# A change to a kernel

A Trainium2 kernel in raw Bass. Each change is traced through the code before it is run; then its result is given, and at the end why.

## The inputs

From the reference program:

~~~python
D_MODEL = 1024
BATCH = 1
SEQ = 512
DEPTH = 2
N_MIXERS = 2
EXPAND = 2
D_INNER = EXPAND * D_MODEL
EPS = 1e-6
GLA_HEADS = 4
GLA_KEY_DIM = D_MODEL // 2
GLA_DK = GLA_KEY_DIM // GLA_HEADS
GLA_DV = D_INNER // GLA_HEADS
GLA_GATE_RANK = 16
GLA_GATE_TAU = 16.0
GLA_CHUNK = 64
GLA_IN = 2 * GLA_KEY_DIM + 2 * D_INNER + GLA_GATE_RANK
S5_GROUP = 16
S5_GROUPS = D_INNER // S5_GROUP
S5_STATE = 64
S5_DT_MIN = 1e-3
S5_DT_MAX = 1e-1
S5_IN = 2 * D_INNER
N_GLA = (DEPTH + 1) // 2
N_S5 = DEPTH // 2
DEPTH_2 = 1
N_META = 16
ROPE_THETA = 10000.0
BLOCK_Q = 128
MLA_HEADS = 8
MLA_Q_RANK = 256
MLA_KV_RANK = 128
MLA_NOPE_DIM = 64
MLA_ROPE_DIM = 32
MLA_QK_DIM = MLA_NOPE_DIM + MLA_ROPE_DIM
MLA_V_DIM = 64
DSA_HEADS = 8
DSA_HEAD_DIM = 64
IDX_HEADS = 8
IDX_DIM = 64
TOPK_MAX = 256
MIX_WIDTH = MLA_HEADS * MLA_V_DIM + DSA_HEADS * DSA_HEAD_DIM
C_IN = sum(IN_SIZES)
D_FF_RAW = -(-8 * D_MODEL // 3)
D_FF = -(-D_FF_RAW // 256) * 256
_drawn_inputs = setup_inputs
def setup_inputs(seed=0):
    out = dict(first_inputs(seed))
    for name, value in second_inputs(seed + 1).items():
        if name != "x":
            out[name + "_2"] = value
    return out
def setup_inputs(seed=0):
    import zlib
    import numpy as np
    out = dict(_drawn_inputs(seed))
    spreads = {}
    factors = {'gla_norm': 3.199,
     'gla_head_gain': 5.782,
     's5_norm': 8.0,
     's5_lam_re': 8.0,
     's5_log_dt': 2.708,
     's5_b_re': 3.427,
     's5_b_im': 3.424,
     's5_c_re': 3.442,
     's5_c_im': 3.415,
     's5_b_glu': 8.0,
     'final_norm': 3.691,
     'attn_norm_g_2': 3.568,
     'mla_q_norm_g_2': 8.0,
     'mla_kv_norm_g_2': 8.0,
     'ffn_norm_g_2': 3.735,
     'final_norm_g_2': 2.783}
    for name, (base, spread) in spreads.items():
        noise = np.random.default_rng([zlib.crc32(name.encode()), seed]).standard_normal(out[name].shape)
        drawn = base * np.exp(spread * noise) if base else spread * noise
        out[name] = __import__('jax').numpy.asarray(drawn.astype(out[name].dtype))
    for name, factor in factors.items():
        out[name] = (out[name] * factor).astype(out[name].dtype)
    return out
~~~

## The kernel

This version passes the check below. Parts that the changes do not touch are left out, as marked.

~~~python
import math
from contextlib import ExitStack
import numpy as np
import concourse.bass as bass
from concourse import mybir
F32 = mybir.dt.float32
I32 = mybir.dt.int32
U32 = mybir.dt.uint32
F32R = mybir.dt.float32r
ALU = mybir.AluOpType
ACT = mybir.ActivationFunctionType
AX_X = mybir.AxisListType.X
P = 128
T = 512
D = 1024
KD = D // P
EPS = 1e-6
GH, GDK, GDV, GCH, GRANK, GTAU = 4, 128, 512, 64, 16, 16.0
DI = 2 * D
KI = DI // P
G_Q, G_K, G_V, G_Z, G_R = 0, 512, 1024, 3072, 5120
NPAIR = T // P
NCH = T // GCH
SG, SGRP, SP_ = 128, 16, 64
TB = 8
NB = T // TB
NB1 = NB + 1
# ... lines 28 to 36 stand in the diff
TPAD = 640
MH, MQR, MKR, MNOPE, MROPE, MV = 8, 256, 128, 64, 32, 64
MQK = MNOPE + MROPE
DH, DHD = 8, 64
TOPK = 128
# ... lines 42 to 53 left out
PV_GLA, PV_BG, PV_HG, PV_S5, PV_BGLU, PV_DS, PV_FIN, PV_ATT, PV_GQ, PV_GKV, PV_FFN, PV_FIN2, PV_N = \
# ... lines 55 to 93 left out
        self.t, self.loads, self.slot = t, loads, t % 2
class Plan:
    def __init__(self):
        self.loads, self.tiles, self.last_use, self.value = [], {}, [], []
        self.n, self.count = 0, [0] * NSLOT
        self.size = []
    def load(self, *parts):
        n = len(self.loads)
        self.size.append(max(at + int(np.prod(shape)) for _, at, shape, *_ in parts))
        self.loads.append(parts)
        self.count[n % NSLOT] += 16 * len(parts)
        self.value.append(self.count[n % NSLOT])
        self.last_use.append(None)
        return n
# ... lines 108 to 114 left out
def build(nc, a, out):
    w1 = a["gla_w_in"][0].rearrange("(k p) m -> p k m", p=P)
    wo1 = a["gla_w_out"][0].rearrange("(k p) m -> p k m", p=P)
    w2 = a["s5_w_in"][0].rearrange("(k p) m -> p k m", p=P)
    wg2 = a["s5_w_glu"][0].rearrange("(k p) m -> p k m", p=P)
# ... lines 120 to 127 left out
    plan = Plan()
    def pairs(stage, w, c0, n):
        for m in range(0, n, 2):
            ld = plan.load((w[:, :, c0 + m * P:c0 + (m + 2) * P], 0, (KD, 2 * P)))
            plan.tile(stage, ld)
            plan.tile(stage, ld)
    def singles(stage, w, n):
        for m in range(n):
            plan.tile(stage, plan.load((w[:, :, m * P:(m + 1) * P], 0, (KI, P))))
    def token_major(stage, w, c0, n, tiles):
        for m in range(n):
            lds = [plan.load((w[:, 4 * j:4 * j + 4, c0 + m * T:c0 + (m + 1) * T], 0, (4, T))) for j in range(2)]
            for _ in range(tiles):
                plan.tile(stage, *lds)
    pairs("gla_q", w1, G_Q, 4)
    pairs("gla_k", w1, G_K, 4)
    plan.tile("gla_r", plan.load((w1[:, :, G_R + GRANK - P:G_R + GRANK], 0, (KD, P))))
    token_major("gla_v", w1, G_V, 4, 2)
    pairs("gla_z", w1, G_Z, KI)
    singles("gla_out", wo1, KD)
# ... lines 148 to 167 stand in the diff
    plan.tile("ckv", ld)
    plan.tile("kr", ld)
    pairs("qs", w3, A_QS, 4)
    pairs("ks", w3, A_KS, 4)
    pairs("qi", w3, A_QI, 4)
    ld = plan.load((w3[:, :, A_KI:A_WI], 0, (KD, P), slice(0, 64)), (w3[:, :, A_KI:A_WI], 0, (KD, P), slice(64, P)),
                   (w3[:, :, A_WI:A_END], KD * P, (KD, 8)))
    plan.tile("ki", ld)
    plan.tile("wi", ld)
    token_major("vs", w3, A_VS, 1, 3)
    ld = plan.load((wuq, 0, (2, MH * MQK)))
    for _ in range(MH):
        plan.tile("uq", ld)
    ld = plan.load((wukv, 0, (MH * P,)))
    for _ in range(MH):
        plan.tile("ukn", ld)
    for _ in range(3):
        plan.tile("ukvv", ld)
    pairs("attn_out", wo3, 0, KD)
    for m in range(KF):
        ld = plan.load((wga[:, :, m * P:(m + 1) * P], 0, (KD, P)), (wup[:, :, m * P:(m + 1) * P], KD * P, (KD, P)))
        plan.tile("ffn_up", ld)
    for m in range(KD):
        plan.tile("ffn_down", *[plan.load((wdn[:, 11 * j:11 * j + 11, m * P:(m + 1) * P], 0, (11, P))) for j in range(2)])
    tiles = plan.tiles
# ... lines 193 to 199 left out
    SPLITS, VALS, split_at, val_at = {}, {}, 0, 0
    for name, k, counted in (("gla", KD, 1), ("gla2", KD, 1), ("o", KI, 1), ("s5", KD, 1), ("g", KI, 0), ("z", KI, 1),
                             ("attn", KD, 1), ("cq", 2, 1), ("ckv", 1, 1), ("oa", KD, 0), ("ffn", KD, 1), ("h", KF, 0)):
        SPLITS[name] = (split_at, k)
# ... lines 204 to 213 left out
    with ExitStack() as ctx:
# ... lines 215 to 219 left out
        def place(name, shape, at=None, dt=F32):
            size = int(np.prod(shape[1:])) * 4
            off = (top[0] if at is None else at) + 31 & -32
            t = nc.alloc_sbuf_tensor_at(name, list(shape), dt, offset=off)
            if at is None:
                top[0] = off + size
            ends.append(off + size)
            return t, off + size
# ... lines 228 to 231 left out
        ring_lo, _ = place("ring_lo", [P, NSLOT, SLOT], ring_off, F32R)
# ... lines 233 to 235 left out
        pv = keep("pv", [P, PV_N])
        pvr_off = top[0] + 31 & -32
        pvr = keep("pvr", [P, 2 * P])
        sq = keep("sq", [P, 2, T2])
        rsc = keep("rsc", [P, 8])
        rs1 = keep("rs1", [P, T])
# ... lines 242 to 245 left out
        XT = keep("XT", [P, KD, T])
        lo = top[0] + 31 & -32
        K1 = 1024
        HTh, _ = place("HTh", [P, KD, T], lo, F32R)
        HTl, _ = place("HTl", [P, KD, T], lo + 16 * K1, F32R)
        QG, _ = place("QG", [P, GH, T], lo + 32 * K1)
        KG, _ = place("KG", [P, GH, T], lo + 40 * K1)
        LA, _ = place("LA", [P, GH, T], lo + 48 * K1)
        ATT = LA
        KE, _ = place("KE", [P, NPAIR, GH * GDK], lo + 56 * K1)
        V, _ = place("V", [P, NPAIR, DI], lo + 64 * K1)
        xtok, _ = place("xtok", [P, NPAIR, D], lo + 64 * K1)
# ... lines 258 to 265 left out
        S, _ = place("S", [P, 3, GH * GDV], lo)
        O, _ = place("O", [P, KI, T], lo + 96 * K1)
        Ol, _ = place("Ol", [P, KI, T], lo + 96 * K1, F32R)
        Oh, _ = place("Oh", [P, KI, T], lo + 64 * K1, F32R)
        HT2h, _ = place("HT2h", [P, KD, T], lo + 32 * K1, F32R)
        HT2l, _ = place("HT2l", [P, KD, T], lo + 48 * K1, F32R)
        SZ, _ = place("SZ", [P, 2, T], lo)
        gmask, o = place("gmask", [P, T], lo + 128 * K1)
        dec, _ = place("dec", [P, GH, NCH], o)
# ... lines 275 to 284 left out
        r8f8, _ = place("r8f8", [P, 2, P], pvr_off)
# ... lines 286 to 294 left out
        U, _ = place("U", [P, KI, T], lo + 64 * K1)
        HT5h, _ = place("HT5h", [P, KD, T], lo + 96 * K1, F32R)
        HT5l, _ = place("HT5l", [P, KD, T], lo + 112 * K1, F32R)
        def factor_at(name, off):
            return place(name, [P, BG, TB * SGRP], off)[0]
        KM = [factor_at(f"KM{p_}", xt_off + 4 * K1 * p_) for p_ in range(2)]
        W1 = [factor_at("W10", lo), factor_at("W11", lo + 4 * K1), factor_at("W12", xt_off + 8 * K1)]
        M, o = place("M", [P, BG, NB1], xt_off + 12 * K1)
        assert o <= lo
        Bn = [factor_at(f"Bn{p_}", lo + (8 + 4 * p_) * K1) for p_ in range(2)]
        w_tmp = factor_at("w_tmp", lo + 16 * K1)
        WB = factor_at("WB", lo + 20 * K1)
        b_tmp = factor_at("b_tmp", lo + 26 * K1)
        M_tmp, _ = place("M_tmp", [P, BG, NB1], lo + 128 * K1)
        YB, YIN = sq[:, 0, 0:T], sq[:, 1, 0:T]
        SZ5 = [rs1[:, 0:T], ssq[:, 0:T]]
# ... lines 311 to 317 stand in the diff
        U2h, o = place("U2h", [P, KD, TPAD], o, F32R)
        U2l, att_lo = place("U2l", [P, KD, TPAD], o, F32R)
        o = u2_lo
        Km, o = place("Km", [P, MH, T2], o)
        Qm, o = place("Qm", [P, MH, T], o)
        PB, o = place("PB", [P, 3, TPAD], o)
        assert o <= att_lo
        OAh, _ = place("OAh", [P, KD, T], u2_lo, F32R)
        o = att_lo
        Vm, o = place("Vm", [P, 5, MH * MV], o)
        MT, _ = place("MT", [P, D], att_lo)
# ... lines 329 to 342 left out
        OAl, _ = place("OAl", [P, KD, T], oa_lo, F32R)
# ... lines 344 to 346 left out
        CK, _ = place("CK", [P, T2], o)
# ... lines 348 to 353 left out
        U3h, _ = place("U3h", [P, KD, T], xt_off, F32R)
        U3l, o = place("U3l", [P, KD, T], u2_lo, F32R)
        HF, _ = place("HF", [P, KF, T], o)
# ... lines 357 to 361 left out
        PS = ctx.enter_context(nc.psum_tensor("PS", [P, 4, 512], F32))
        PA = ctx.enter_context(nc.psum_tensor("PA", [P, 4, 512], F32))
        def sem(name):
            return ctx.enter_context(nc.semaphore(name))
        landed = [sem(f"landed{i}") for i in range(NSLOT)]
        tile_done = sem("tile_done")
        slot_free = [sem("slot_free0"), sem("slot_free1")]
        con_in, pv_in, x_in, wg_in, out_done = sem("con_in"), sem("pv_in"), sem("x_in"), sem("wg_in"), sem("out_done")
        pv_ps, pv_sb = sem("pv_ps"), sem("pv_sb")
        rs_ps = sem("rs_ps")
        squares_summed, half_used = sem("squares_summed"), sem("half_used")
        whi_ready, wlo_ready = sem("whi_ready"), sem("wlo_ready")
        val_ready, xhi_ready, xlo_ready = sem("val_ready"), sem("xhi_ready"), sem("xlo_ready")
        xT_ps, xT_sb = sem("xT_ps"), sem("xT_sb")
        sq_ready, sq_used, std_ready, rstd_ready, normed = (
            sem("sq_ready"), sem("sq_used"), sem("std_ready"), sem("rstd_ready"), sem("normed"))
        act_chain, dve_chain, pool_chain = sem("act_chain"), sem("dve_chain"), sem("pool_chain")
        wg_zero, gate_ps, gate_ev, gl_ready, la_ready, ex_ready, de_ready, kx_ready, qkg_ready, ke_ready = (
            sem("wg_zero"), sem("gate_ps"), sem("gate_ev"), sem("gl_ready"), sem("la_ready"), sem("ex_ready"),
            sem("de_ready"), sem("kx_ready"), sem("qkg_ready"), sem("ke_ready"))
        keT_ps, keT_sb, att_ps, att_sb, kv_ps, S_ready, o_ps, o_sb = (
            sem("keT_ps"), sem("keT_sb"), sem("att_ps"), sem("att_sb"), sem("kv_ps"), sem("S_ready"), sem("o_ps"), sem("o_sb"))
        par_in, gx_ready, tp_ready, pt_ps, pt_sb, pw_ready, sin_ready = (
            sem("par_in"), sem("gx_ready"), sem("tp_ready"), sem("pt_ps"), sem("pt_sb"), sem("pw_ready"), sem("sin_ready"))
        u_out = [sem(f"u_out{i}") for i in range(4)]
# ... lines 387 to 392 stand in the diff
            sem("km_ready"), sem("v_ps"), sem("m_ready"), sem("y_ps"), sem("y_sb"))
        frac_ready, rot_ready, dk_ready, rot_used, yd_ready, gelu_done = (
            sem("frac_ready"), sem("rot_ready"), sem("dk_ready"), sem("rot_used"), sem("yd_ready"), sem("gelu_done"))
        ident = con[:, C_ID:C_ID + P]
        ones = con[:, C_ONE:C_ONE + P]
        def read_out(eng, tile):
            eng.wait_ge(slot_free[tile.slot], tile.t // 2 + 1)
        mt_in, mt_ps, mt_sb, rt_in, pad_zero = sem("mt_in"), sem("mt_ps"), sem("mt_sb"), sem("rt_in"), sem("pad_zero")
        ro_ps, ro_read, roped, kr_copied, pb_zero = sem("ro_ps"), sem("ro_read"), sem("roped"), sem("kr_copied"), sem("pb_zero")
        score_ps, score_free, relu_ready, acc_used, max_ready, exp_ready, rsum_ready, p_ready = (
            sem("score_ps"), [sem("score_free0"), sem("score_free1")], sem("relu_ready"), sem("acc_used"), sem("max_ready"),
            sem("exp_ready"), sem("rsum_ready"), sem("p_ready"))
        pT_ps, pT_sb, pv_out_ps, oa_ready = sem("pT_ps"), sem("pT_sb"), sem("pv_out_ps"), sem("oa_ready")
        silu_ready, ot_ps, ot_sb = sem("silu_ready"), sem("ot_ps"), sem("ot_sb")
# ... lines 407 to 411 left out
        def split(ap, i):
# ... lines 413 to 433 left out
        def selection_rounds(kind, i, h):
            if kind == "mla":
                return i, 2 if i == 0 or h < 2 else 1
            return i + 1, {4: 1, 5: 1, 6: 2, 7: 2}.get(h, 0) if i + 1 < NPAIR else 0
        for i in range(NPAIR):
# ... lines 439 to 444 stand in the diff
        TWO_PI = 6.283185
        def by_block(ap):
            return ap.rearrange("p (n s) -> p s n", s=TB)
        def sn(ap):
# ... lines 449 to 453 left out
        def parts_view(n, shape, at=0):
            return slot_view(n, shape, at, ring_hi), slot_view(n, shape, at, ring_lo)
        def both(pair, *index):
            return tuple(x[index] for x in pair)
        WIDE = [name for name in NORMS if NORMS[name][2] >= 4]
        def summed(name, i):
            return sum(NORMS[other][2] - 2 for other in WIDE[:WIDE.index(name)]) + max(i, 1)
# ... lines 461 to 465 left out
        def scale_rows(width):
            return PA[:, 0:2, :].rearrange("p a b -> p (a b)")[:, 0:width]
        def low_parts(eng, n):
            if n in DVE_LOADS:
# ... lines 470 to 477 stand in the diff
                eng.wait_ge(xlo_ready, sum(SPLITS[name]))
            else:
                eng.wait_ge(normed, PLAIN[name] + NORMS[name][2])
        KV_ORDER = [(c, h) for tt in range(NPAIR) for h in range(GH) for c in (2 * tt, 2 * tt + 1) if c < NCH - 1]
        KV_COUNT = {ch: n + 1 for n, ch in enumerate(KV_ORDER)}
        def halves(ap, width):
            return ap.rearrange("p (h n) -> p h n", h=2)
        def pe_program(pe):
            def weights_in(n):
                low_parts(pe, n)
            def open_tile(tile):
                weights_in(tile.loads[0])
                if tile.t >= 2:
                    pe.wait_ge(slot_free[tile.slot], tile.t // 2)
# ... lines 492 to 495 left out
            def feature_tile(tile, weights, rhs, nk, width=T, rows=P, split=None):
                open_tile(tile)
                for k in range(nk):
                    if split:
                        pe.wait_ge(xlo_ready, SPLITS[split][0] + k + 1)
                    w, x = weights(k), rhs(k)
                    if width == T:
                        m = product(PS[0:rows, 2 * tile.slot, 0:T], w, x, k == 0, k == nk - 1)
                    else:
                        for h in range(2):
                            m = product(PS[0:rows, 2 * tile.slot + h, 0:HALF], w, tuple(y[:, h * HALF:(h + 1) * HALF] for y in x),
                                        k == 0, k == nk - 1)
                m.then_inc(tile_done, 1)
            def pair_stage(stage, rhs, width=T, split=None, then=None):
                first = tiles[stage][:2] if split else []
                for tile in first:
                    open_tile(tile)
                for k in range(KD if split else 0):
                    pe.wait_ge(xlo_ready, SPLITS[split][0] + k + 1)
                    for i, tile in enumerate(first):
# ... lines 516 to 518 left out
                        if k == KD - 1:
                            m.then_inc(tile_done, 1)
# ... lines 521 to 527 left out
            def single_stage(stage, rhs, split=None):
                for i, tile in enumerate(tiles[stage]):
                    w = parts_view(tile.loads[0], (KI, P))
                    feature_tile(tile, lambda k: both(w, slice(None), k), rhs, KI, split=split if i == 0 else None)
# ... lines 532 to 534 left out
            def token_stage(stage, x, ntiles):
                for i, tile in enumerate(tiles[stage]):
                    first = 2 * (i % ((ntiles + 1) // 2))
# ... lines 538 to 577 left out
            pe.transpose(PS[:, 0, 0:PV_N], pvr[0:PV_N, 0:P], con[0:PV_N, C_ID:C_ID + PV_N]).then_inc(pv_ps, 1)
# ... lines 579 to 638 left out
                            m = pe.matmul(dst[:, r], S[:, (c - 1) % 3, es], QG[:, h, c * GCH:(c + 1) * GCH],
                                          start=False, stop=c == 2 * tt + 1)
                    m.then_inc(o_ps, 1)
                    no += 1
            pair_stage("gla_z", lambda k: both((HT2h, HT2l), slice(None), k), split="gla2",
# ... lines 644 to 656 stand in the diff
                pe.wait_ge(small_in[b % 2], 16 * 7 * (b // 2 + 1))
                if b > 0:
                    pe.wait_ge(cz_sb, b)
                pe.transpose(PS[:, 3, 0:P], CN[:, b % 2, 0:P], ident)
                pe.transpose(PS[:, 3, P:2 * P], CN[:, b % 2, SP_:SP_ + P], ident).then_inc(c_ps, 1)
            def b_to_rows(b, h):
# ... lines 663 to 665 left out
                for g in range(4):
                    ins = pe.transpose(PS[:, 1, g * P:(g + 1) * P], Bn[b % 2][:, 4 * h + g, :], ident)
# ... lines 668 to 694 left out
            first = tiles["s5_u"][:S5_FIRST]
            open_tile(first[0])
            open_tile(first[1])
            w = parts_view(first[0].loads[0], (KD, 2 * P))
            for k in range(KD):
                pe.wait_ge(xlo_ready, SPLITS["s5"][0] + k + 1)
                for i in range(2):
                    ins = product(PS[:, 2 * first[i].slot, 0:T], both(w, slice(None), k, slice(i * P, (i + 1) * P)),
                                  both((HT5h, HT5l), slice(None), k), k == 0, k == KD - 1)
                    if k == KD - 1:
# ... lines 705 to 728 stand in the diff
                if len(beside) > 1:
                    dense(*beside[1], 0, 3)
                if b + 1 < NBATCH:
                    inside(b + 1)
                if len(beside) > 1:
                    dense(*beside[1], 3, 6)
# ... lines 735 to 743 stand in the diff
            for k in range(KD):
                m = pe.transpose(PA[:, 2, k * NM:(k + 1) * NM], MT[0:NM, k * P:(k + 1) * P], con[0:NM, C_ID:C_ID + NM])
            m.then_inc(mt_ps, 1)
            norm("attn", T2)
            U2 = (U2h, U2l)
            def queries(k):
                return both(U2, slice(None), k, slice(NM, T2))
            def keyed(k):
                return both(U2, slice(None), k, slice(0, T2))
            pair_stage("cq", queries, split="attn")
            w = parts_view(tiles["ckv"][0].loads[0], (KD, A_QS - A_CKV))
# ... lines 755 to 786 left out
            m.then_inc(tile_done, 1)
# ... lines 788 to 791 left out
            pe.wait_ge(xlo_ready, sum(SPLITS["cq"]))
# ... lines 793 to 797 left out
            pe.wait_ge(xlo_ready, sum(SPLITS["ckv"]))
# ... lines 799 to 803 left out
            for i, tile in enumerate(tiles["ukvv"]):
# ... lines 805 to 808 left out
                m.then_inc(tile_done, 1)
# ... lines 810 to 823 left out
            def with_values(m):
                kind, i, h = ATT_UNITS[m]
# ... lines 826 to 889 left out
        def act_program(act):
            chain = [0]
            def link(ins):
                chain[0] += 1
                ins.then_inc(act_chain, 1)
                act.wait_ge(act_chain, chain[0])
# ... lines 896 to 928 left out
            def split_weights(upto):
                while done[0] <= min(upto, len(plan.loads) - 1):
                    n = done[0]
                    done[0] += 1
                    act.wait_ge(landed[n % NSLOT], plan.value[n])
                    act.activation(ring_hi[:, n % NSLOT, 0:plan.size[n]], ring[:, n % NSLOT, 0:plan.size[n]], ACT.Copy)\
                        .then_inc(whi_ready, 1)
            def high(name, i, src, dst):
                if name in VALS:
                    act.wait_ge(val_ready, VALS[name] + i + 1)
                act.activation(dst, src, ACT.Copy).then_inc(xhi_ready, 1)
# ... lines 940 to 985 left out
            def value(i):
                tile = tiles["gla_v"][i]
                split_weights(tile.loads[-1] + 1)
                act.wait_ge(tile_done, tile.t + 1)
                tt = (i % 2) * 2
                act.activation(V[:, tt:tt + 2, (i // 2) * T:(i // 2 + 1) * T], PS[:, 2 * tile.slot:2 * tile.slot + 2, :], ACT.Copy)\
                    .then_inc(slot_free[tile.slot], 1)
# ... lines 993 to 995 left out
            for h in range(GH):
# ... lines 997 to 1003 left out
                act.activation(la_e[:], la_e[:], ACT.Ln, bias=con[:, C_ONE:C_ONE + 1]).then_inc(gl_ready, 1)
# ... lines 1005 to 1026 left out
            for tt in range(NPAIR):
                for h in range(GH):
                    act.wait_ge(o_ps, n + 1)
                    act.activation(O[:, 4 * h:4 * h + 4, tt * P:(tt + 1) * P],
                                   PA[:, 2 + n % 2, :].rearrange("p (e c) -> p e c", e=4), ACT.Copy).then_inc(o_sb, 1)
# ... lines 1032 to 1035 left out
            for i, tile in enumerate(tiles["gla_z"]):
# ... lines 1037 to 1040 left out
                if i >= 2:
                    act.wait_ge(val_ready, VALS["o"] + i - 1)
                act.wait_ge(tile_done, tile.t + 1)
                act.activation(SZ[:, i % 2, :], PS[:, 2 * tile.slot, :], ACT.Silu).then_inc(slot_free[tile.slot], 1)
                if i > 0:
                    high("o", i - 1, O[:, i - 1, :], Oh[:, i - 1, :])
            high("o", KI - 1, O[:, KI - 1, :], Oh[:, KI - 1, :])
            output_squares("gla_out", "s5", lambda k: XT[:, k, :])
            for i in range(KD):
                high("s5", i, sq[:, i % 2, 0:T], HT5h[:, i, :])
            def u_tile(m):
                tile = tiles["s5_u"][m]
                act.wait_ge(tile_done, tile.t + 1)
                act.activation(U[:, m, :], PS[:, 2 * tile.slot, :], ACT.Copy).then_inc(slot_free[tile.slot], 1)
                read_out(act, tile)
# ... lines 1056 to 1071 stand in the diff
                    act.wait_ge(w_ready, b - 1)
                act.activation(CZ[:, b % 2, :], PS[:, 3, 0:2 * P], ACT.Copy).then_inc(cz_sb, 1)
            def rotations_of(b):
                act.wait_ge(frac_ready, b + 1)
                act.activation(rot_s[:], rot_c[:], ACT.Sin, scale=sg2pi[:, 0:1]).then_inc(rot_ready, 1)
                act.wait_ge(rot_ready, 2 * b + 1)
                link(act.activation(rot_c[:], rot_c[:], ACT.Abs))
                act.activation(rot_c[:], rot_c[:], ACT.Sin, scale=-TWO_PI, bias=con[:, C_HPI:C_HPI + 1]).then_inc(rot_ready, 1)
                if b > 0:
                    act.wait_ge(m_ready, b)
                act.activation(dk[:, :, 1:NB1], r8f8[:, 0, b * BG:(b + 1) * BG].unsqueeze(2).broadcast_to([P, BG, NB]), ACT.Copy)\
                    .then_inc(dk_ready, 1)
            def b_rows(b, h):
# ... lines 1085 to 1087 left out
                act.activation(WB[:, 4 * h:4 * h + 4, :], PS[:, 1, :].rearrange("p (g m) -> p g m", g=4), ACT.Copy).then_inc(wb_sb, 1)
# ... lines 1089 to 1098 left out
            def outputs_of(b):
# ... lines 1100 to 1102 left out
                act.activation(YB, PA[:, 0, :], ACT.Copy).then_inc(y_sb, 1)
# ... lines 1104 to 1107 left out
            def gelu(b):
                act.wait_ge(yd_ready, b + 1)
                act.activation(U[:, b, :], U[:, b, :], ACT.Gelu_apprx_tanh).then_inc(gelu_done, 1)
            split_weights(S5_LOAD + 2)
            u_tile(0)
            u_tile(1)
            columns(0)
            columns(1)
            u_tile(2)
            b_rows(0, 0)
            b_rows(0, 1)
            u_tile(3)
            rotations_of(0)
            masked(0)
# ... lines 1122 to 1162 stand in the diff
            output_squares("s5_out", "fin", lambda k: XT[:, k, :])
            act.wait_ge(mt_ps, 1)
            act.activation(X2[:, :, 0:NM], PA[:, 2, 0:KD * NM].rearrange("p (k m) -> p k m", k=KD), ACT.Copy).then_inc(mt_sb, 1)
            act.wait_ge(mt_sb, 1)
            for i in range(KD):
# ... lines 1168 to 1171 left out
            def wide(tile, dst, rows=slice(0, P)):
                split_weights(tile.loads[-1] + 1)
                act.wait_ge(tile_done, tile.t + 1)
                act.activation(dst.rearrange("p (h n) -> p h n", h=2), PS[rows, 2 * tile.slot:2 * tile.slot + 2, 0:HALF], ACT.Copy)\
                    .then_inc(slot_free[tile.slot], 1)
# ... lines 1177 to 1196 left out
            act.wait_ge(tile_done, tile.t + 1)
            act.activation(WI[:], PS[:, 2 * tile.slot, 0:NPAIR * 8].rearrange("p (i h) -> p i h", i=NPAIR), ACT.Copy, scale=8 ** -0.5)\
                .then_inc(slot_free[tile.slot], 1)
            def values(stage, dst):
                for i, tile in enumerate(tiles[stage]):
                    split_weights(tile.loads[-1] + 1)
                    act.wait_ge(tile_done, tile.t + 1)
                    nb = 2 if i < 2 else 1
                    act.activation(dst[:, 2 * i:2 * i + nb, :], PS[:, 2 * tile.slot:2 * tile.slot + nb, :], ACT.Copy)\
                        .then_inc(slot_free[tile.slot], 1)
# ... lines 1207 to 1265 left out
        def dve_program(dve):
            chain = [0]
            def link(ins):
                chain[0] += 1
                ins.then_inc(dve_chain, 1)
                dve.wait_ge(dve_chain, chain[0])
            def low(name, i, src, hi, lo_):
                dve.wait_ge(xhi_ready, SPLITS[name][0] + i + 1)
                dve.tensor_tensor(lo_, src, hi.bitcast(F32), ALU.subtract).then_inc(xlo_ready, 1)
# ... lines 1275 to 1467 left out
            for i in range(KD + 1):
                if i < KD:
                    if i >= 2:
                        dve.wait_ge(xlo_ready, SPLITS["s5"][0] + i - 1)
                    stt(out=sn(sq[:, i % 2, 0:T]), in0=by_block(XT[:, i, :]), scalar=pv[:, PV_S5 + i:PV_S5 + i + 1],
                        in1=by_block(scale_rows(T)), op0=ALU.mult, op1=ALU.mult).then_inc(val_ready, 1)
# ... lines 1474 to 1485 left out
            def b_factors(b):
# ... lines 1487 to 1494 left out
                tt(Bn[p][:], Bn[p][:], b_tmp[:], ALU.add).then_inc(bf_ready, 1)
# ... lines 1496 to 1502 left out
            def scan(b):
# ... lines 1504 to 1521 left out
                tt(M[:], M[:], M_tmp[:], ALU.add).then_inc(m_ready, 1)
            def low_weights(n):
                at = slice(0, plan.size[n])
                dve.wait_ge(whi_ready, n + 1)
                tt(ring_lo[:, n % NSLOT, at], ring[:, n % NSLOT, at], ring_hi[:, n % NSLOT, at].bitcast(F32), ALU.subtract).then_inc(wlo_dve, 1)
# ... lines 1527 to 1529 left out
            b_factors(1)
            dve.wait_ge(xt_out, 16)
            link(dve.memset(M[:].rearrange("p g n -> p (g n)"), 0.0))
            for b in range(NBATCH):
# ... lines 1534 to 1556 stand in the diff
            low("z", KI - 1, Z[:, KI - 1, :], Zh[:, KI - 1, :], Zl[:, KI - 1, :])
            dve.wait_ge(xt_in, 16)
            for i, tile in enumerate(tiles["s5_out"]):
                dve.wait_ge(tile_done, tile.t + 1)
                tt(by_block(XT[:, i, :]), by_block(XT[:, i, :]), sn(PS[:, 2 * tile.slot, :]), ALU.add).then_inc(slot_free[tile.slot], 1)
                sum_squares("fin", i - 1)
            for tile in tiles["s5_out"][-2:]:
                read_out(dve, tile)
            norm("fin", lambda k: XT[:, k, :], lambda k: X2[:, k, NM:T2], PV_FIN, T, then=lambda k: sum_squares("attn", k - 1, T2))
# ... lines 1566 to 1578 left out
            for stage in ROT_STAGES:
                if stage == "qm":
                    dve.wait_ge(tile_done, tiles["vs"][-1].t + 1)
# ... lines 1582 to 1584 left out
                for j, (x, lo_row, hi_row, t0, c, tile) in enumerate(rotations(stage)):
# ... lines 1586 to 1594 left out
                    tt(x[r, :], x[r, :], ro[r, n % 2, 0:width], ALU.add).then_inc(roped, 1)
            n_idx = n_att = 0
            def output(m):
                kind, i, h = ATT_UNITS[m]
# ... lines 1599 to 1604 left out
            for n, (kind, i, h) in enumerate(UNITS):
# ... lines 1606 to 1629 left out
                bias = cb if kind == "mla" else selb[:, 0:nk]
# ... lines 1631 to 1671 left out
        def pool_program(pool):
# ... lines 1673 to 1678 left out
            def split_weights(upto):
                while done[0] <= min(upto, len(plan.loads) - 1):
                    n = done[0]
                    done[0] += 1
                    if n in DVE_LOADS:
                        continue
                    at = slice(0, plan.size[n])
                    pool.wait_ge(whi_ready, n + 1)
                    pool.tensor_tensor(ring_lo[:, n % NSLOT, at], ring[:, n % NSLOT, at], ring_hi[:, n % NSLOT, at].bitcast(F32),
                                       ALU.subtract).then_inc(wlo_ready, 1)
                    low_parts(pool, n)
# ... lines 1690 to 1698 left out
            def link(ins):
                chain[0] += 1
                ins.then_inc(pool_chain, 1)
                pool.wait_ge(pool_chain, chain[0])
            for b in range(NBATCH):
# ... lines 1704 to 1713 left out
                pool.tensor_tensor(W1[b % 3][:], W1[b % 3][:], w_tmp[:], ALU.add).then_inc(w_ready, 1)
                pool.wait_ge(w_ready, b + 1)
            split_weights(tiles["s5_out"][-1].loads[0])
            pool.wait_ge(tile_done, tiles["s5_out"][-1].t + 1)
# ... lines 1718 to 1720 left out
            pool.wait_ge(tile_done, tiles["ukvv"][-1].t + 1)
# ... lines 1722 to 1730 left out
        def sp_program(sp):
            def factor_loads(b):
                gs = slice(b * BG, (b + 1) * BG)
                if b == 0:
                    sp.wait_ge(tile_done, tiles["gla_z"][-1].t + 1)
                if b >= 2:
                    sp.wait_ge(c_ps, b - 1)
                    sp.wait_ge(bf_ready, b - 1)
                here = small_in[b % 2]
                for k, name in enumerate(("s5_c_re", "s5_c_im", "s5_c_re")):
                    sp.dma_start(CN[:, b % 2, k * SP_:(k + 1) * SP_], a[name][0, gs].rearrange("g i p -> (g i) p")).then_inc(here, 16)
                for k in range(2):
                    for r, name in enumerate(("s5_b_re", "s5_b_im")):
                        rows = slice(((r + k) % 2) * SP_, ((r + k) % 2 + 1) * SP_)
                        sp.dma_start(BZ[rows, b % 2, k], a[name][0, gs].rearrange("g p j -> p g j")).then_inc(here, 16)
            def read_back(b):
                sp.wait_ge(y_out, 16 * TB * (b + 1))
                if b > 0:
                    sp.wait_ge(yd_ready, b)
                sp.dma_start(YIN, y_dram[b * P:(b + 1) * P, :]).then_inc(y_in, 16)
            def u_loads(b):
                sp.wait_ge(u_out[b % 4], 16 * (b // 4 + 1))
                if b >= 2:
                    sp.wait_ge(y_ps, b - 1)
                src = u_dram[b * P:(b + 1) * P, :].rearrange("(g j) (s n) -> s j g n", g=BG, s=TB)
                for s in range(TB):
                    sp.dma_start(UB[s * SGRP:(s + 1) * SGRP, b % 2], src[s]).then_inc(ub_in[b % 2], 16)
            def beside_batch(b):
                if 1 <= b and b + 1 < NBATCH:
                    u_loads(b + 1)
                if b + 3 < NBATCH:
                    factor_loads(b + 3)
                if b > 0:
# ... lines 1764 to 1769 stand in the diff
                        sp.wait_ge(half_used, HALVES.index(n - NSLOT) + 1)
                    else:
                        sp.wait_ge(tile_done, plan.last_use[n - NSLOT] + 1)
                for src, at, shape, *cols in parts:
                    dst = slot_view(n, shape, at)
                    sp.dma_start(dst[:, :, cols[0]] if cols else dst, src).then_inc(landed[n % NSLOT], 16)
                if n == S5_LOAD:
                    factor_loads(0)
                    factor_loads(1)
                if n == S5_LOAD + 2:
                    sp.wait_ge(val_ready, VALS["s5"] + KD)
                    sp.dma_start(xt_dram.rearrange("(k p) n -> p k n", p=P), XT[:]).then_inc(xt_out, 16)
                if n == S5_LOAD + 3:
# ... lines 1783 to 1799 stand in the diff
            sp.wait_ge(out_done, 16 * NPAIR)
        block = ctx.enter_context(nc.Block())
        @block.tensor
        def _(pe):
# ... lines 1804 to 1830 left out
~~~

## The check

Each version is built for the chip and then run in the instruction-level simulator with its race detector on. The run must end, and the outputs must be finite and agree with the reference within bounds. A version can fail by a data race, a semaphore race, a deadlock, NaN or inf, wrong values, a read of memory that it has not written, or a refusal by the build. The simulator fills memory that was never written with NaN and refuses most reads of bytes that still belong to an earlier tile.

## Change 1, to the kernel above

~~~diff
--- before.py
+++ after.py
@@ -28,9 +28,12 @@
 BG = 8
 NBATCH = SG // BG
 S5_FIRST = 4
-BESIDE = {b: (("s5_z", b), ("s5_z", b + 1)) if b % 2 == 0 else (("s5_u", b + 3), ("s5_u", b + 4)) for b in range(12)}
-BESIDE[13] = (("s5_z", 12),)
-S5_LAST = (13, 14, 15)
+GA = 8
+DENSE = [tile for j in range(6) for tile in (("s5_u", 4 + 2 * j), ("s5_u", 5 + 2 * j), ("s5_z", 2 * j), ("s5_z", 2 * j + 1))]
+DENSE += [("s5_z", m) for m in range(12, 16)]
+BESIDE = [DENSE[3 * b:3 * b + 3] for b in range(8)] + [DENSE[24:26], DENSE[26:28]]
+BESIDE += [[None, ("glu_a", 0)]] + [[("glu_a", 2 * j + 1), ("glu_a", 2 * j + 2)] for j in range(5)]
+S5_LAST = [("glu_a", m) for m in range(11, 16)]
 NM = 16
 T2 = T + NM
 HALF = T2 // 2
@@ -148,20 +151,27 @@
     s5_load = {}
     def s5_tile(stage, m):
         if (stage, m // 2) not in s5_load:
-            c0 = (0 if stage == "s5_u" else DI) + (m // 2) * 2 * P
-            s5_load[stage, m // 2] = plan.load((w2[:, :, c0:c0 + 2 * P], 0, (KD, 2 * P)))
+            c0 = (DI if stage == "s5_z" else 0) + (m // 2) * 2 * P
+            w = wg2[:, 0:GA] if stage == "glu_a" else w2
+            s5_load[stage, m // 2] = plan.load((w[:, :, c0:c0 + 2 * P], 0, (KD, 2 * P)))
         plan.tile(stage, s5_load[stage, m // 2])
     for m in range(S5_FIRST):
         s5_tile("s5_u", m)
     for b in range(NBATCH):
-        for stage, m in BESIDE.get(b, ()):
-            s5_tile(stage, m)
-    for m in S5_LAST:
-        s5_tile("s5_z", m)
+        for tile in BESIDE[b]:
+            if tile:
+                s5_tile(*tile)
+    for stage, m in S5_LAST:
+        s5_tile(stage, m)
     S5_LOAD = s5_load["s5_u", 0]
-    assert sorted(s5_load.values()) == list(range(S5_LOAD, S5_LOAD + KI))
-    DVE_LOADS = range(S5_LOAD + 3, S5_LOAD + KI)
-    singles("s5_glu", wg2, KI)
+    S5_END = S5_LOAD + KI + KD
+    assert sorted(s5_load.values()) == list(range(S5_LOAD, S5_END)) and GA == KD
+    s5_used = [sum(plan.last_use[n] < tiles_[0].t for n in range(S5_END)) for tiles_ in
+               [[plan.tiles[tile[0]][tile[1]] for tile in BESIDE[b] if tile] for b in range(NBATCH)]]
+    LOWS = [range(s5_used[b - 1] + 3 if b else S5_LOAD + 3, s5_used[b] + 3) for b in range(NBATCH)]
+    DVE_LOADS = range(LOWS[0].start, LOWS[-1].stop)
+    assert DVE_LOADS.stop <= S5_END
+    pairs("s5_glu", wg2[:, GA:], 0, KI)
     singles("s5_out", wo2, KD)
     pairs("cq", w3, A_CQ, 2)
     ld = plan.load((w3[:, :, A_CKV:A_QS], 0, (KD, A_QS - A_CKV)))
@@ -311,7 +321,10 @@
         Z, _ = place("Z", [P, KI, T], lo + 32 * K1)
         Zl, _ = place("Zl", [P, KI, T], lo + 32 * K1, F32R)
         Ul, _ = place("Ul", [P, KI, T], lo + 64 * K1, F32R)
-        Uh, _ = place("Uh", [P, KI, T], lo, F32R)
+        Uh, _ = place("Uh", [P, KI - GA, T], lo, F32R)
+        UAh, _ = place("UAh", [P, GA, T], lo + 96 * K1, F32R)
+        UAl, _ = place("UAl", [P, GA, T], lo + 112 * K1, F32R)
+        ygate, _ = place("ygate", [P, T], lo + 128 * K1)
         Zh, _ = place("Zh", [P, KI, T], lo + 96 * K1, F32R)
         X2, o = place("X2", [P, KD, T2], lo)
         u2_lo = o
@@ -387,6 +400,7 @@
         ub_in, y_out, y_in = [sem("ub_in_even"), sem("ub_in_odd")], sem("y_out"), sem("y_in")
         z_out, z_in, xt_out, xt_in = [sem("z_out0"), sem("z_out1")], sem("z_in"), sem("xt_out"), sem("xt_in")
         km_zero, gz_ready, wlo_dve = sem("km_zero"), sem("gz_ready"), sem("wlo_dve")
+        part_in, gsum_ready, sig_ready = [sem("part_in0"), sem("part_in1")], sem("gsum_ready"), sem("sig_ready")
         small_in = [sem("small_in0"), sem("small_in1")]
         c_ps, cz_sb, bf_ready, b_ps, wb_sb, w_ready, k_ps, km_ready, v_ps, m_ready, y_ps, y_sb = (
             sem("c_ps"), sem("cz_sb"), sem("bf_ready"), sem("b_ps"), sem("wb_sb"), sem("w_ready"), sem("k_ps"),
@@ -439,6 +453,7 @@
             assert TOPK // 8 == sum(selection_rounds(*u)[1] for u in UNITS if u[0] != "idx" and selection_rounds(*u)[0] == i)
         ATT_UNITS = [u for u in UNITS if u[0] != "idx"]
         z_dram = nc.dram_tensor("z_gates", (DI, T), F32, kind="Internal").ap()
+        g_dram = nc.dram_tensor("glu_parts", (DI, T), F32, kind="Internal").ap()
         xt_dram = nc.dram_tensor("xt_rest", (D, T), F32, kind="Internal").ap()
         u_dram = nc.dram_tensor("u_by_block", (DI, T), F32, kind="Internal").ap()
         y_dram = nc.dram_tensor("y_by_block", (DI, T), F32, kind="Internal").ap()
@@ -470,8 +485,8 @@
                 eng.wait_ge(wlo_dve, n - DVE_LOADS.start + 1)
             else:
                 eng.wait_ge(wlo_ready, n + 1 - (len(DVE_LOADS) if n >= DVE_LOADS.stop else 0))
-        def step_load(b):
-            return tiles[BESIDE[b][0][0]][BESIDE[b][0][1]].loads[0]
+        def fresh(i):
+            return (UAh[:, i, :], UAl[:, i, :]) if i < GA else (Uh[:, i - GA, :], Ul[:, i, :])
         HEAD_WITH = {0: 0, 2: 1, 6: 2, 10: 3}
         def norm_applied(eng, name):
             if name in SPLITS:
@@ -644,13 +659,17 @@
                        then=lambda i: norm(f"head{HEAD_WITH[i]}", T) if i in HEAD_WITH else None)
             single_stage("gla_out", lambda k: both((Oh, Ol), slice(None), k), split="o")
             norm("s5", T)
-            def dense(tile, m, k0, k1):
+            def dense(stage, m, k0, k1):
+                tile = tiles[stage][m]
                 if k0 == 0:
                     open_tile(tile)
                 w = parts_view(tile.loads[0], (KD, 2 * P))
                 for k in range(k0, k1):
+                    if stage == "glu_a" and m == 0:
+                        pe.wait_ge(xlo_ready, SPLITS["g"][0] + k + 1)
+                    x = fresh(k) if stage == "glu_a" else both((HT5h, HT5l), slice(None), k)
                     ins = product(PS[:, 2 * tile.slot, 0:T], both(w, slice(None), k, slice((m % 2) * P, (m % 2 + 1) * P)),
-                                  both((HT5h, HT5l), slice(None), k), k == 0, k == KD - 1)
+                                  x, k == 0, k == KD - 1)
                 if k1 == KD:
                     ins.then_inc(tile_done, 1)
             def c_to_columns(b):
@@ -705,24 +724,24 @@
                         ins.then_inc(tile_done, 1)
             c_to_columns(0)
             c_to_columns(1)
-            dense(first[2], 2, 0, KD)
+            dense("s5_u", 2, 0, KD)
             b_to_rows(0, 0)
-            dense(first[3], 3, 0, 4)
+            dense("s5_u", 3, 0, 4)
             b_to_rows(0, 1)
-            dense(first[3], 3, 4, KD)
+            dense("s5_u", 3, 4, KD)
             inside(0)
             for b in range(NBATCH):
-                beside = [(tiles[stage][m], m) for stage, m in BESIDE.get(b, ())]
+                beside = BESIDE[b]
                 if b + 2 < NBATCH:
                     c_to_columns(b + 2)
-                if beside:
+                if beside[0]:
                     dense(*beside[0], 0, 1)
                 additions(b)
-                if beside:
+                if beside[0]:
                     dense(*beside[0], 1, 4)
                 if b + 1 < NBATCH:
                     b_to_rows(b + 1, 0)
-                if beside:
+                if beside[0]:
                     dense(*beside[0], 4, KD)
                 if b + 1 < NBATCH:
                     b_to_rows(b + 1, 1)
@@ -735,9 +754,15 @@
                 outputs(b)
                 if len(beside) > 1:
                     dense(*beside[1], 6, KD)
-            for m in S5_LAST:
-                dense(tiles["s5_z"][m], m, 0, KD)
-            single_stage("s5_glu", lambda k: both((Uh, Ul), slice(None), k), split="g")
+                if len(beside) > 2:
+                    dense(*beside[2], 0, KD)
+            for stage, m in S5_LAST:
+                dense(stage, m, 0, KD)
+            for i, tile in enumerate(tiles["s5_glu"]):
+                w = parts_view(tile.loads[0], (KD, 2 * P))
+                if i == 0:
+                    pe.wait_ge(xlo_ready, sum(SPLITS["g"]))
+                feature_tile(tile, lambda k: both(w, slice(None), k, slice((i % 2) * P, (i % 2 + 1) * P)), lambda k: fresh(GA + k), KI - GA)
             single_stage("s5_out", lambda k: both((Zh, Zl), slice(None), k), split="z")
             norm("fin", T)
             pe.wait_ge(mt_in, 16)
@@ -1056,16 +1081,20 @@
                 if m >= 4:
                     act.wait_ge(u_out[m % 4], 16 * (m // 4))
                 act.dma_start(u_dram[m * P:(m + 1) * P, :], U[:, m, :]).then_inc(u_out[m % 4], 16)
-            def z_tile(m):
-                tile = tiles["s5_z"][m]
+            def resting_tile(stage, m):
+                tile = tiles[stage][m]
                 act.wait_ge(tile_done, tile.t + 1)
-                if m >= 2:
-                    act.wait_ge(z_out[m % 2], 16 * (m // 2))
-                act.activation(SZ5[m % 2], PS[:, 2 * tile.slot, :], ACT.Silu).then_inc(slot_free[tile.slot], 1)
+                n = m if stage == "s5_z" else KI + m
+                if n >= 2:
+                    act.wait_ge(z_out[n % 2], 16 * (n // 2))
+                act.activation(SZ5[n % 2], PS[:, 2 * tile.slot, :], ACT.Silu if stage == "s5_z" else ACT.Copy)\
+                    .then_inc(slot_free[tile.slot], 1)
                 read_out(act, tile)
-                act.dma_start(z_dram[m * P:(m + 1) * P, :], SZ5[m % 2]).then_inc(z_out[m % 2], 16)
+                act.dma_start((z_dram if stage == "s5_z" else g_dram)[m * P:(m + 1) * P, :], SZ5[n % 2]).then_inc(z_out[n % 2], 16)
             def tile_out(stage, m):
-                u_tile(m) if stage == "s5_u" else z_tile(m)
+                u_tile(m) if stage == "s5_u" else resting_tile(stage, m)
+            def part_load(m):
+                act.dma_start(SZ5[m % 2], g_dram[m * P:(m + 1) * P, :]).then_inc(part_in[m % 2], 16)
             def columns(b):
                 act.wait_ge(c_ps, b + 1)
                 if b >= 2:
@@ -1122,41 +1151,54 @@
             for b in range(NBATCH):
                 if b > 0:
                     outputs_of(b - 1)
-                    for stage, m in BESIDE.get(b - 1, ())[1:]:
+                    for stage, m in BESIDE[b - 1][1:]:
                         tile_out(stage, m)
+                if b == GA + 2:
+                    act.wait_ge(gelu_done, GA)
+                    for i in range(GA):
+                        high("g", i, U[:, i, :], fresh(i)[0])
                 if b + 2 < NBATCH:
                     columns(b + 2)
-                split_weights(min(S5_LOAD + 3 + b, S5_LOAD + KI))
+                split_weights(s5_used[b] + 2)
                 if b + 1 < NBATCH:
                     b_rows(b + 1, 0)
-                for stage, m in BESIDE.get(b, ())[:1]:
-                    tile_out(stage, m)
+                if BESIDE[b][0]:
+                    tile_out(*BESIDE[b][0])
                 if b + 1 < NBATCH:
                     b_rows(b + 1, 1)
                     rotations_of(b + 1)
                     masked(b + 1)
-                if b in (6, 10, 14):
-                    for i in range(b - 6, b - 2):
+                if b in (6, 9, 13):
+                    for i in {6: range(4), 9: range(4, 8), 13: range(8, 12)}[b]:
                         gelu(i)
             outputs_of(NBATCH - 1)
+            for stage, m in BESIDE[NBATCH - 1][1:]:
+                tile_out(stage, m)
             act.wait_ge(gelu_done, 12)
-            for i in range(12):
-                high("g", i, U[:, i, :], Uh[:, i, :])
-            z_tile(S5_LAST[0])
+            for i in range(GA, 12):
+                high("g", i, U[:, i, :], fresh(i)[0])
+            def last_out(m):
+                split_weights(tiles["glu_a"][m].loads[0] + 1)
+                tile_out("glu_a", m)
+            last_out(11)
+            last_out(12)
             for b in range(12, NBATCH):
                 gelu(b)
             act.wait_ge(gelu_done, NBATCH)
             for i in range(12, NBATCH):
-                high("g", i, U[:, i, :], Uh[:, i, :])
-            for m in S5_LAST[1:]:
-                z_tile(m)
+                high("g", i, U[:, i, :], fresh(i)[0])
+            for m in range(13, KI):
+                last_out(m)
+            for i in range(2):
+                act.wait_ge(z_out[i], 16 * KI)
+                part_load(i)
             for i, tile in enumerate(tiles["s5_glu"]):
                 split_weights(tile.loads[-1] + 1)
-                if i >= 2:
-                    act.wait_ge(val_ready, VALS["z"] + i - 1)
-                act.wait_ge(tile_done, tile.t + 1)
-                act.activation(sq[:, i % 2, 0:T], PS[:, 2 * tile.slot, :], ACT.Sigmoid, bias=pv[:, PV_BGLU + i:PV_BGLU + i + 1])\
-                    .then_inc(slot_free[tile.slot], 1)
+                act.wait_ge(gsum_ready, i + 1)
+                act.activation(sq[:, i % 2, 0:T], sq[:, i % 2, 0:T], ACT.Sigmoid, bias=pv[:, PV_BGLU + i:PV_BGLU + i + 1])\
+                    .then_inc(sig_ready, 1)
+                if i + 2 < KI:
+                    part_load(i + 2)
                 if i > 0:
                     high("z", i - 1, Z[:, i - 1, :], Zh[:, i - 1, :])
             high("z", KI - 1, Z[:, KI - 1, :], Zh[:, KI - 1, :])
@@ -1534,23 +1576,37 @@
                 scan(b)
                 if b + 1 < NBATCH:
                     turns(b + 1)
-                if DVE_LOADS.start + b in DVE_LOADS:
-                    low_weights(DVE_LOADS.start + b)
+                if b == GA + 2:
+                    for i in range(GA):
+                        low("g", i, U[:, i, :], *fresh(i))
+                for n in LOWS[b]:
+                    low_weights(n)
                 if b + 2 < NBATCH:
                     b_factors(b + 2)
                 if b > 0:
                     add_skip(b - 1)
             add_skip(NBATCH - 1)
             dve.wait_ge(y_ps, NBATCH)
-            for i in range(KI):
-                low("g", i, U[:, i, :], Uh[:, i, :], Ul[:, i, :])
+            for i in range(GA, KI):
+                low("g", i, U[:, i, :], *fresh(i))
             dve.wait_ge(z_in, 16)
             for i, tile in enumerate(tiles["s5_glu"]):
-                dve.wait_ge(xlo_ready, SPLITS["g"][0] + i + 1)
-                link(tt(rs1[:], Uh[:, i, :].bitcast(F32), Ul[:, i, :].bitcast(F32), ALU.add))
-                tt(Z[:, i, :], Z[:, i, :], rs1[:], ALU.mult).then_inc(gz_ready, 1)
+                if i < GA:
+                    y = U[:, i, :]
+                else:
+                    dve.wait_ge(xlo_ready, SPLITS["g"][0] + i + 1)
+                    if i > GA:
+                        dve.wait_ge(gz_ready, i)
+                    link(tt(ygate[:], fresh(i)[0].bitcast(F32), fresh(i)[1].bitcast(F32), ALU.add))
+                    y = ygate[:]
+                tt(Z[:, i, :], Z[:, i, :], y, ALU.mult).then_inc(gz_ready, 1)
                 dve.wait_ge(gz_ready, i + 1)
-                read_out(dve, tile)
+                dve.wait_ge(tile_done, tile.t + 1)
+                dve.wait_ge(part_in[i % 2], 16 * (i // 2 + 1))
+                if i >= 2:
+                    dve.wait_ge(val_ready, VALS["z"] + i - 1)
+                tt(sq[:, i % 2, 0:T], PS[:, 2 * tile.slot, :], SZ5[i % 2], ALU.add).then_inc(gsum_ready, 1)
+                dve.wait_ge(sig_ready, i + 1)
                 tt(Z[:, i, :], Z[:, i, :], sq[:, i % 2, 0:T], ALU.mult).then_inc(val_ready, 1)
                 if i > 0:
                     low("z", i - 1, Z[:, i - 1, :], Zh[:, i - 1, :], Zl[:, i - 1, :])
@@ -1764,6 +1820,7 @@
                     read_back(b - 1)
             for tt in range(NPAIR):
                 sp.dma_start(xtok[:, tt, :], a["x"][0, tt * P:(tt + 1) * P, :]).then_inc(x_in, 16)
+            batches = 0
             for n, parts in enumerate(plan.loads):
                 if n >= NSLOT:
                     if n - NSLOT in HALVES:
@@ -1783,17 +1840,19 @@
                     u_loads(0)
                     u_loads(1)
                     factor_loads(2)
-                if S5_LOAD + 4 <= n < S5_LOAD + KI:
-                    beside_batch(n - S5_LOAD - 4)
-                if n == S5_LOAD + KI:
-                    for b in range(KI - 4, NBATCH):
-                        beside_batch(b)
+                while S5_LOAD + 4 <= n < S5_END and batches < NBATCH and s5_used[batches] + 3 <= n + 1:
+                    beside_batch(batches)
+                    batches += 1
+                if n == S5_END - 1:
+                    while batches < NBATCH:
+                        beside_batch(batches)
+                        batches += 1
                     read_back(NBATCH - 1)
                     sp.wait_ge(y_ps, NBATCH)
-                    sp.dma_start(XT[:], xt_dram.rearrange("(k p) n -> p k n", p=P)).then_inc(xt_in, 16)
                     for i in range(2):
                         sp.wait_ge(z_out[i], 16 * KI // 2)
                     sp.dma_start(Z[:], z_dram.rearrange("(k p) n -> p k n", p=P)).then_inc(z_in, 16)
+                    sp.dma_start(XT[:], xt_dram.rearrange("(k p) n -> p k n", p=P)).then_inc(xt_in, 16)
             for tt in range(NPAIR):
                 sp.wait_ge(ot_sb, tt + 1)
                 sp.dma_start(out[0, tt * P:(tt + 1) * P, :], OT[:, tt, :]).then_inc(out_done, 16)
~~~

### Trace

1. The diff, hunk by hunk.
- Constants: `DENSE` lists 28 tiles. `BESIDE` has 3 per batch for b=0..7, 2 for b=8 and b=9, `[None, glu_a 0]` for b=10, and two `glu_a` for b=11..15. `S5_LAST` is `glu_a` 11..15.
- Plan: 24 S5 loads, `s5_used`, `LOWS`, `DVE_LOADS`; `s5_glu` becomes pairs over the upper half of k.
- Buffers: `Uh` shrinks to 8 rows; `UAh`, `UAl` at lo+96K and lo+112K; `ygate` at lo+128K.
- Semaphores `part_in`, `gsum_ready`, `sig_ready`; DRAM `g_dram`; helper `fresh`.
- PE: `dense` takes a stage, a third beside tile, a new `s5_glu` loop.
- ACT: `resting_tile`, `part_load`, early highs at b=10, `last_out`, an in-place sigmoid on `sq`.
- DVE: early lows, `LOWS`, a new gate loop reading PSUM.
- SP: `beside_batch` paced by `s5_used`; the Z load before the XT load.

2. Load counts, relative to `S5_LOAD`. DENSE tile d uses load 2+d//2. `s5_used` is then 2,3,5,6,8,9,11,12,14,15,16,16,17,18,19,20. The last tile, d=43, uses load 23, so 24 loads, equal to KI+KD. `LOWS[15]` stops at 23, so `DVE_LOADS.stop <= S5_END` holds. Load 23 is left to the pool queue, which goes on after its batches with `split_weights(tiles["s5_out"][-1].loads[0])`. The build assertions hold.

3. Do low halves arrive before PE needs them? Batch 0's third tile (z0) needs load 3. It runs after `outputs(0)`, and `LOWS[0]`={3,4} follows `scan(0)`. Batch 1 needs 3,4: present. Batch 2 needs 5,5,6: 5 is in `LOWS[1]`, 6 in `LOWS[2]` after `scan(2)`, and its tile is third. Batch 11 needs 16,17, and `LOWS[9]` reaches 17. Batch 15 needs 20,21, and `LOWS[14]` reaches 21. ACT's `split_weights(s5_used[b] + 2)` supplies the high half of each.

4. Does `UAh` (lo+96K, 16 KiB) overwrite `HT5h` while it is still read? The last HT5 reader is z15, the second tile of batch 9. At b=10 ACT first runs `tile_out` for `BESIDE[9][1:]`, whose `act.wait_ge(tile_done, tile.t + 1)` covers z15. The highs follow. `UAl` over `HT5l` is written by DVE after `dve.wait_ge(xhi_ready, ...)`. Ordered.

5. Does PE hang at `glu_a` 0 in batch 10? It waits `xlo_ready` for g rows 0..7. DVE issues those after `scan(10)` and `turns(11)`; `additions(10)` and both `b_to_rows(11, .)` come earlier on PE. ACT's `gelu_done` wait of 8 is met by gelus 0..3 at b=6 and 4..7 at b=9; `gelu(7)` needs `add_skip(7)`, which DVE runs in iteration 8. The bodies of `turns` and `masked` are left out; the printed lines show no cycle.

6. `z_out` reuse: z tiles put 8×16=128 on each semaphore. Part n=16 first waits `z_out[0]` at 16*8=128, so SP's wait of `16 * KI // 2`=128 can be met only by z stores. ACT then waits 256 on each before `part_load(0)` and `part_load(1)`, so `g_dram` is written before it is read back. `part_load(i+2)` follows `gsum_ready` i+1, so DVE has finished with that `SZ5` half.

7. SP at n=23: `read_back(15)` waits on `y_out`, which ACT's `outputs_of(15)` leads to, and on `yd_ready` 15. `last_out(12)` needs load 23, issued before those waits. `last_out(14)` needs load 24, after waits that ACT has already enabled. No cycle is visible.

8. `ygate` shares lo+128K with `M_tmp`. DVE's `dve.wait_ge(y_ps, NBATCH)` comes after every scan's result has been consumed, so the last `M_tmp` use is past. For i<8 the loop takes `U[:, i, :]` directly, and that row is intact because its low part went to `UAl`.

9. Zh also covers `UAh`/`UAl`. ACT's first `high("z", 0, ...)` comes after `gsum_ready` 2, which follows `tile_done` of an `s5_glu` tile, hence after every `glu_a` matmul. The Trainium skill (TensorE) states that matmuls start and complete in program order.

10. The release of the `s5_glu` PSUM slots. The removed ACT lines were `act.activation(sq..., PS[:, 2 * tile.slot, :], ACT.Sigmoid, ...)` with `.then_inc(slot_free[tile.slot], 1)`, and DVE's `read_out(dve, tile)` went with them. What replaces that increment? The PSUM reader is now `tt(sq[:, i % 2, 0:T], PS[:, 2 * tile.slot, :], SZ5[i % 2], ALU.add).then_inc(gsum_ready, 1)`. The sigmoid ends `.then_inc(sig_ready, 1)`. The two Z products increment `gz_ready` and `val_ready`; `low` increments `xlo_ready`, `high` increments `xhi_ready`. None touches `slot_free`.

11. Does PE still wait on it? The new loop calls `feature_tile`, which begins with `open_tile(tile)`, and that runs `pe.wait_ge(slot_free[tile.slot], tile.t // 2)`. Let `s5_glu` tile 0 have number t.
- Tile 0 needs t//2 releases on its slot. The last earlier one is `glu_a` 14's, from `resting_tile`. It opens.
- Tile 1, t+1, needs `glu_a` 15's release. It opens.
- Tile 2, t+2, needs t//2+1 on tile 0's slot. The only missing release is tile 0's own, which no instruction makes.

The counts are exact: `read_out` treats t//2+1 as the value after tile t has been read, so there is no spare increment. `resting_tile` and `u_tile` still add one per tile, no more.

12. Trip by trip: DVE i=0 and i=1 finish, with ACT sigmoids 0 and 1. DVE i=2 reaches `dve.wait_ge(tile_done, tile.t + 1)` for tile 2, which PE never starts. ACT stops at `act.wait_ge(gsum_ready, 3)`. Later tiles, `s5_out` included, sit behind PE's wait, so no one else can post the missing release.

13. Operand legality: the new add has one PSUM input and one SBUF input with an SBUF output, which VectorE allows. `wg2[:, GA:]` gives (8, 256) per load, the same 2048 elements as other pair loads.

14. Weighing: the memory overlaps and reused semaphores examined close on printed waits. The missing `slot_free` increment is certain on every schedule: PE should block opening `s5_glu` tile 2, with ACT and DVE waiting behind it. The forecast is a deadlock.

Verdict before the run: it deadlocks (chance of passing: 3 in 100).

### Result

The version deadlocked.

~~~text
DeadlockException: Deadlock detected!
simulate(): machine quiescent with 42 timeline(s) still parked — deadlock:
  core 0 I-10518: parked on SemWait { wait: SyncWait { sync_type: semaphore, id: 174, ant_name: Some("gsum_ready"), wait_mode: sem_ge_imm, wait_value: Some(3), wait_reg: None }, receive_overhead_ns: 8 }
  core 0 I-13067: parked on SemWait { wait: SyncWait { sync_type: semaphore, id: 103, ant_name: Some("tile_done"), wait_mode: sem_ge_imm, wait_value: Some(92), wait_reg: None }, receive_overhead_ns: 11 }
  core 0 I-14938: parked on SemWait { wait: SyncWait { sync_type: semaphore, id: 116, ant_name: Some("whi_ready"), wait_mode: sem_ge_imm, wait_value: Some(57), wait_reg: None }, receive_overhead_ns: 35 }
  core 0 I-15746: parked on SemWait { wait: SyncWait { sync_type: semaphore, id: 103, ant_name: Some("tile_done"), wait_mode: sem_ge_imm, wait_value: Some(93), wait_reg: None }, receive_overhead_ns: 0 }
  core 0 I-4329: parked on SemWait { wait: SyncWait { sync_type: semaphore, id: 105, ant_name: Some("slot_free1"), wait_mode: sem_ge_imm, wait_value: Some(45), wait_reg: None }, receive_overhead_ns: 29 }
[cut]
~~~

## Trying a fix

Steps 10 to 12 found it: PE is parked on `slot_free1` at 45 opening `s5_glu` tile 2, t = 91; DVE waits for `tile_done` 92, ACT for `gsum_ready` 3. DVE's PSUM read must release the slot; ACT can await that same exact count.

~~~diff
--- before.py
+++ after.py
@@ -401,5 +401,5 @@
         z_out, z_in, xt_out, xt_in = [sem("z_out0"), sem("z_out1")], sem("z_in"), sem("xt_out"), sem("xt_in")
         km_zero, gz_ready, wlo_dve = sem("km_zero"), sem("gz_ready"), sem("wlo_dve")
-        part_in, gsum_ready, sig_ready = [sem("part_in0"), sem("part_in1")], sem("gsum_ready"), sem("sig_ready")
+        part_in, sig_ready = [sem("part_in0"), sem("part_in1")], sem("sig_ready")
         small_in = [sem("small_in0"), sem("small_in1")]
         c_ps, cz_sb, bf_ready, b_ps, wb_sb, w_ready, k_ps, km_ready, v_ps, m_ready, y_ps, y_sb = (
@@ -1195,5 +1195,5 @@
             for i, tile in enumerate(tiles["s5_glu"]):
                 split_weights(tile.loads[-1] + 1)
-                act.wait_ge(gsum_ready, i + 1)
+                read_out(act, tile)
                 act.activation(sq[:, i % 2, 0:T], sq[:, i % 2, 0:T], ACT.Sigmoid, bias=pv[:, PV_BGLU + i:PV_BGLU + i + 1])\
                     .then_inc(sig_ready, 1)
@@ -1606,5 +1606,5 @@
                 if i >= 2:
                     dve.wait_ge(val_ready, VALS["z"] + i - 1)
-                tt(sq[:, i % 2, 0:T], PS[:, 2 * tile.slot, :], SZ5[i % 2], ALU.add).then_inc(gsum_ready, 1)
+                tt(sq[:, i % 2, 0:T], PS[:, 2 * tile.slot, :], SZ5[i % 2], ALU.add).then_inc(slot_free[tile.slot], 1)
                 dve.wait_ge(sig_ready, i + 1)
                 tt(Z[:, i, :], Z[:, i, :], sq[:, i % 2, 0:T], ALU.mult).then_inc(val_ready, 1)
~~~

Each `s5_glu` tile now posts one release, which both opens the tile two later and tells ACT that the sum is in `sq`. DVE waits for `sig_ready` before the next sum, so no uncounted release can reach ACT's wait early. The remaining risk is a race or left-out wait in the gate loop and `s5_out`, never reached before; the printed waits order both, so a pass is likely. Chance of passing: 86 in 100.

The patched version passed the check.

The patched version passes, so the release and ACT's `read_out` work together in the simulator; no hunk was tested alone, and the patched version was not run on a chip. It cures the fault and gives up no overlap and no part of the change; the printed code shows no other place to mend. The forecast's "never reached before" is false of the gate loop, whose first two trips ran; `s5_out` was not reached.

## Why change 1 failed

The rule comes from the code: `open_tile` waits `slot_free[tile.slot]` for `tile.t // 2`, so every tile must post one release on its slot. Before change 1 the ACT sigmoid was the PSUM reader of `s5_glu` and posted it.

The stages before hold 41 GLA tiles and 48 S5 tiles, so `s5_glu` starts at t=89, in slot 1.

A chip would hang as well: the missing increment is in the program, and the Trainium skill's page on debugging hangs lists unsatisfiable semaphore waits among the causes.

The trace in hindsight. The forecast was right. Steps 10 and 11 decided it, and both hold, as do the stop points of step 12.

Recounted from t=89, the first three tiles need 44, 45 and 45 releases, as step 11 has it symbolically. The `s5_used` list, `LOWS`, and the `z_out` values 128 and 256 also recount.

Step 5 rested partly on the left-out bodies of `turns` and `masked`. The failing run stopped in the `s5_glu` loop, so batch 10 did not hang; the patched version clears the overlaps of steps 4, 8 and 9 in the simulator.

To carry over. When a change moves the read of a PSUM tile to another engine, check that the release that the next user of that slot waits for is still posted, by the new read or by something ordered after it, and recount that semaphore as far as the first tile that reuses a slot of the changed stage, here its third.
